# A change to a kernel

A Trainium2 kernel in Tile. Each change is traced through the code before it is run; then its result is given, and at the end why.

## The inputs

From the reference program:

~~~python
D_MODEL = 1024
BATCH = 1
SEQ = 512
DEPTH = 2
HEAD_DIM = 64
MIX_WIDTH = D_MODEL
ATT_Q_HEADS = (MIX_WIDTH // 2) // HEAD_DIM
ATT_KV_HEADS = 2
ATT_GROUP = ATT_Q_HEADS // ATT_KV_HEADS
ATT_WIDTH = ATT_Q_HEADS * HEAD_DIM
ATT_KV_WIDTH = ATT_KV_HEADS * HEAD_DIM
WINDOW = 128
BLOCK = 128
RWKV_HEADS = (MIX_WIDTH // 4) // HEAD_DIM
RWKV_WIDTH = RWKV_HEADS * HEAD_DIM
DECAY_LORA = 64
ICLR_LORA = 64
GATE_LORA = 128
RWKV_GN_EPS = 64e-5
CONV_WIDTH = MIX_WIDTH - ATT_WIDTH - RWKV_WIDTH
CONV_K = 3
ATT_PROJ_WIDTH = ATT_WIDTH + 2 * ATT_KV_WIDTH
RWKV_SIZES = (RWKV_WIDTH, RWKV_WIDTH, RWKV_WIDTH, DECAY_LORA, ICLR_LORA, GATE_LORA)
RWKV_PROJ_WIDTH = 3 * RWKV_WIDTH + DECAY_LORA + ICLR_LORA + GATE_LORA
CONV_PROJ_WIDTH = 3 * CONV_WIDTH
PROJ_WIDTH = ATT_PROJ_WIDTH + RWKV_PROJ_WIDTH + CONV_PROJ_WIDTH
D_FF = 2816
N_MOD = 9
EPS = 1e-6
kernel_name = "hymba_style_hybrid_swa_rwkv7_shortconv_macaron_adaln"
_drawn_inputs = setup_inputs
def setup_inputs(seed: int = 0) -> dict:
    key = jax.random.key(seed)
    ks = iter(jax.random.split(key, 32))
    nrm = lambda shape, s: jax.random.normal(next(ks), shape, jnp.float32) * s
    L, D = DEPTH, D_MODEL
    return {
        'x': nrm((BATCH, SEQ, D), 1.0),
        'c': nrm((BATCH, D), 1.0),
        'w_ada': nrm((L, D, N_MOD * D), 0.1 * D ** -0.5),
        'b_ada': nrm((L, N_MOD * D), 0.01),
        'g_ffn1': 1.0 + nrm((L, D), 0.05),
        'w_ffn1_in': nrm((L, D, 2 * D_FF), D ** -0.5),
        'w_ffn1_out': nrm((L, D_FF, D), D_FF ** -0.5),
        'g_mix': 1.0 + nrm((L, D), 0.05),
        'w_mix_in': nrm((L, D, PROJ_WIDTH), D ** -0.5),
        'w_mix_out': nrm((L, MIX_WIDTH, D), MIX_WIDTH ** -0.5),
        'att_q_gain': 1.0 + nrm((L, HEAD_DIM), 0.05),
        'att_k_gain': 1.0 + nrm((L, HEAD_DIM), 0.05),
        'att_sinks': nrm((L, ATT_Q_HEADS), 1.0),
        'rwkv_mu': jax.random.uniform(next(ks), (L, RWKV_PROJ_WIDTH), jnp.float32),
        'rwkv_w0': jax.random.uniform(next(ks), (L, RWKV_WIDTH), jnp.float32, -6.0, -1.0),
        'rwkv_w_w2': nrm((L, DECAY_LORA, RWKV_WIDTH), 0.1 * DECAY_LORA ** -0.5),
        'rwkv_a0': nrm((L, RWKV_WIDTH), 0.1),
        'rwkv_a_w2': nrm((L, ICLR_LORA, RWKV_WIDTH), 0.1 * ICLR_LORA ** -0.5),
        'rwkv_g_w2': nrm((L, GATE_LORA, RWKV_WIDTH), GATE_LORA ** -0.5),
        'rwkv_k_k': 1.0 + nrm((L, RWKV_WIDTH), 0.1),
        'rwkv_k_a': 1.0 + nrm((L, RWKV_WIDTH), 0.1),
        'rwkv_r_k': nrm((L, RWKV_HEADS, HEAD_DIM), 0.1),
        'rwkv_gn_w': 1.0 + nrm((L, RWKV_WIDTH), 0.05),
        'rwkv_gn_b': nrm((L, RWKV_WIDTH), 0.01),
        'conv_w': nrm((L, CONV_K, CONV_WIDTH), CONV_K ** -0.5),
        'g_ffn2': 1.0 + nrm((L, D), 0.05),
        'w_ffn2_in': nrm((L, D, 2 * D_FF), D ** -0.5),
        'w_ffn2_out': nrm((L, D_FF, D), D_FF ** -0.5),
    }
def setup_inputs(seed=0):
    import zlib
    import numpy as np
    out = dict(_drawn_inputs(seed))
    spreads = {}
    factors = {'att_q_gain': 6.777,
     'att_k_gain': 7.327,
     'att_sinks': 12.419,
     'rwkv_w_w2': 8.0,
     'rwkv_a0': 3.526,
     'rwkv_a_w2': 3.645,
     'rwkv_gn_w': 3.338,
     'rwkv_gn_b': 8.0}
    for name, (base, spread) in spreads.items():
        noise = np.random.default_rng([zlib.crc32(name.encode()), seed]).standard_normal(out[name].shape)
        drawn = base * np.exp(spread * noise) if base else spread * noise
        out[name] = __import__('jax').numpy.asarray(drawn.astype(out[name].dtype))
    for name, factor in factors.items():
        out[name] = (out[name] * factor).astype(out[name].dtype)
    return out
~~~

## The kernel

This version passes the check below. Parts that the changes do not touch are left out, as marked.

~~~python
import math
from contextlib import ExitStack, contextmanager, nullcontext
import concourse.bass as bass
import concourse.tile as tile
from concourse import mybir
from concourse._compat import with_exitstack
F32 = mybir.dt.float32
F32R = mybir.dt.float32r
I32 = mybir.dt.int32
AF = mybir.ActivationFunctionType
ALU = mybir.AluOpType
AXL = mybir.AxisListType
ORDER = mybir.DependencyInfo(mybir.DependencyClass.Sync, mybir.DependencyReason.DATA)
P = 128
D = 1024
T = 512
L = 2
KD = D // P
FF = 2816
NF = FF // P
EPS = 1e-6
GN_EPS = 64e-5
NB = T // P
CH = 64
NC = T // CH
HB = math.exp(-0.5) / 2
BASE = 16
QE = False
TILES = ("key", "value", "q0", "q1", "q2", "q3", "lo", "k0", "r0", "v0", "c0", "u0", "o0", "k1", "r1", "v1", "gate", "c1", "u1", "o1")
STEPS = ("c0","w1","S00","x0","w1","C00","x1","c1","w1",4,"q0","q1",4,"q2","q3","D01","x2","x3","T0",4,"q4","q5","D02","x4","x5",4,"q6","q7",2,"T1",2,"u","D03","v","x6","x7","D11",2,"r","S10",1,"a0","a1","C10",1,"n0","n1","a2","l0","a3","l1","n2","n3",2,"S12","a4","l2","a5","l3",2,"C12","S13","n4","n5","a6","l4","a7","l5",2,"C13","n6","n7",1,"l6","l7",1)
PAD = 26
# ... lines 32 to 42 stand in the diff
    cols, n = {}, 0
    for name, w in spec:
        cols[name] = (n, n + w)
        n += w
    return cols, n
PAR, NPAR = _columns((
    ("b_ada", 72), ("g1", 8), ("gm", 8), ("g2", 8), ("qg", 1), ("kg", 1), ("sinks", 8),
    ("mu", 8), ("w0", 2), ("a0", 2), ("kk", 2), ("ka", 2), ("rk", 2), ("gnw", 2), ("gnb", 2),
    ("cw", 6),
))
CON, NCON = _columns((
    ("ident", P), ("bones", P), ("su", CH), ("iu", CH), ("diag", CH),
    ("lev0", CH), ("lev1", CH), ("i64", CH), ("mc", P), ("mp", P), ("mq", P),
))
@with_exitstack
def trunk_kernel(ctx, tc, ins, out, layers=L, phases=("ffn1", "mix", "ffn2")):
    nc = tc.nc
    PSUM = bass.MemoryType.PSUM
    const = ctx.enter_context(tc.tile_pool(name="const", bufs=1))
    small_ = ctx.enter_context(tc.tile_pool(name="small", bufs=2))
    hp_ = ctx.enter_context(tc.tile_pool(name="hres", bufs=1))
    wp = ctx.enter_context(tc.tile_pool(name="wp", bufs=3))
    hn0 = ctx.enter_context(tc.tile_pool(name="hn0", bufs=2))
    hnp = ctx.enter_context(tc.tile_pool(name="hnp", bufs=2 * KD - 2))
    hnp.tile([P, GAP // 4], F32, name="gap", tag="gap", bufs=1)
    sp = ctx.enter_context(tc.tile_pool(name="sp", bufs=2))
    ps = ctx.enter_context(tc.tile_pool(name="ps", bufs=4, space=PSUM))
    dram = ctx.enter_context(tc.tile_pool(name="dram", bufs=1, space=bass.MemoryType.DRAM))
    tt, stt, ts = nc.vector.tensor_tensor, nc.vector.scalar_tensor_tensor, nc.vector.tensor_scalar
    act, mm = nc.scalar.activation, nc.tensor.matmul
    def E(name="e", dt=F32):
        return sp.tile([P, T], dt, name=name, tag="e", bufs=4)
    BANKS = ("mm", "r0", "r1", "x")
    turn = [0]
    def psum(shape, name, tag="x"):
        return ps.tile(shape, F32, name=name, tag=tag, bufs=2)
    def psmm(tags=("mm",)):
        turn[0] += 1
        return psum([P, T], "ps_mm", tags[turn[0] % len(tags)])
    def mm3(acc, w, k, x, sl, start, stop):
        wH, wL, xH, xL = w[0][:, k], w[1][:, k], x[0][:, sl], x[1][:, sl]
        mm(acc, wH, xH, start=start, stop=False)
        mm(acc, wH, xL, start=False, stop=False)
        mm(acc, wL, xH, start=False, stop=stop)
    def mm6(acc, w, k, x, start, stop):
        for n, (a, b) in enumerate(((0, 0), (0, 1), (1, 0))):
            for sl in HALVES:
                mm(acc[:, sl], w[a][:, k], x[b][:, sl], start=start and n == 0 and sl is HALVES[0], stop=stop and n == 2, skip_group_check=True)
    def split(hi, lo, src):
        nc.scalar.copy(hi, src)
        return nc.vector.tensor_sub(lo, src, hi.bitcast(F32))
    def rows_of(k, names):
        pool = hnp if k else hn0
        return tuple(pool.tile([P, T], F32R, name=n, tag="hn") for n in names)
    ALL = slice(0, T)
# ... lines 98 to 136 left out
    todo = [(l, i, k) for l in range(layers) for i in range(9) for k in range(KD)][2 * KD :]
    def ada_dot(out_, w, crep):
        stt(w, w, 1.0, crep, ALU.mult, ALU.mult, accum_out=out_)
    silu_c = []
    def ada_plan(plan, bufs, crow):
        begun, last, done, rows = {}, [], [0], {}
        for p, own in plan:
            last.extend((p, b, todo.pop(0)) for b in own)
        def load(p):
            for n in range(done[0], len(last)):
                q, b, (l, i, k) = last[n]
                if n in rows or q > p + 1 or any(last[m][1] == b for m in range(done[0], n)):
                    continue
                rows[n] = bufs[b]
                nc.gpsimd.dma_start(bufs[b], ins["wadaT"][l, i, k])
        def dot(p, behind=None):
            n = done[0]
            if n == len(last) or last[n][0] != p:
                return
            l, i, k = last[n][2]
            if (l, i) not in mod:
                mod[l, i] = const.tile([P, KD], F32, name=f"mod{l}_{i}")
            k0 = begun.setdefault((l, i), k)
            with tc.issue_after(behind.ins) if behind else nullcontext():
                ada_dot(mod[l, i][:, k : k + 1], rows[n], crow[0])
                if k == KD - 1 or n == len(last) - 1:
                    v = mod[l, i][:, k0 : k + 1]
                    tt(v, v, prm(l, "b_ada")[:, i * KD + k0 : i * KD + k + 1], ALU.add)
            done[0] += 1
            load(p)
        return load, dot
# ... lines 168 to 181 left out
    def norm(l, g, ish, isc, ss, whole_=False):
# ... lines 183 to 187 left out
        def stats(sl):
# ... lines 189 to 192 left out
            act(r, pt, AF.Sqrt, bias=vals["eps"], scale=1.0 / D)
# ... lines 194 to 229 left out
    def projector(srcs, hn, tags, pts=None, ahead=0, ready=None):
# ... lines 231 to 234 left out
        if pts is None:
# ... lines 236 to 238 left out
            for sl in (first_, second_):
                for k in range(KD):
                    for w, pt in zip(ws, pts):
                        mm3(pt[:, sl], w, k, hn[k], sl, k == 0 and sl is first_, k == KD - 1 and sl is second_)
                    yield
        else:
            ws.extend(None for _ in pts)
# ... lines 246 to 257 left out
    def residual(pt, i, gate, ss, sl=ALL):
        done = stt(h[i][:, sl], pt, gate[:, i : i + 1], h[i][:, sl], ALU.mult, ALU.add)
        add_ss(ss, i, sl)
        return done
    def last_residual(pt, i, gate, ss, sl):
        residual(pt, i, gate, None, sl)
        return None if ss is None else square(i, sl)
    HAND = {mybir.EngineType.DVE, mybir.EngineType.Activation}
    def close(tiles, gate, ss, steps, raws):
        stats, spread, apply, low, ahead = steps
        lo_, hi_ = HALVES
        def run(pt, seq, sl, first, at=()):
            for n, (w, k, x) in enumerate(seq):
                mm3(pt, w, k, x, sl, first and n == 0, n == len(seq) - 1)
                for m, f in at:
# ... lines 273 to 281 left out
        with tc.manual_schedule(engines=HAND):
            for i, pt, rest, seq in tiles:
                first = pt is None
                pt = bank() if first else pt[:, : T // 2]
                run(pt, rest, lo_, first)
                into_ss(half(i, pt, lo_), lo_)
            (i, _, _, seq), (i2, _, _, seq2) = tiles
# ... lines 289 to 307 left out
    def ffn(l, w_in, w_pair, w_s, hn, im, ss, upcoming, then, ready, first=None, late=None):
# ... lines 309 to 312 left out
        with tc.tile_pool(name="act", bufs=1) as ap_:
            com = {n: tuple(ap_.tile([P, 4, H2], F32R, name=x, tag="com", bufs=8) for x in ("comH", "comL")) for n in ("P1", "P2", "T3", "T4")}
            ap_.tile([P, (512 - GAP) // 4], F32, name="gap", tag="gap")
            R = [ap_.tile([P, 2, 2, T], F32, name="raw", tag="raw", bufs=NU) for _ in range(NU)]
            spare = [R[-2][:, 0], R[-2][:, 1], R[-1][:, 0], R[-1][:, 1]]
            flat = lambda x: x.rearrange("p i t -> p (i t)")
            n_first = 4 if first else 2
            tiles = (t for t in projector([w_in[l, j, g] for j in range(2 * n_first) for g in range(2)], hn, BANKS[:3], first, 1, ready) if t is not None)
            waiting, done, after, low = [], [None], [None], [None]
# ... lines 322 to 340 left out
            def combine(name):
                tags = {"P1": "first", "P2": "sum1", "T3": "first"} if first else {"P1": "crep", "P2": "sum1", "T3": "crep"}
# ... lines 343 to 367 left out
            crow = []
            load_rows, dot_ = ada_plan(list(DOTS[l, im].items()), [flat(R[n // 2][:, n % 2]) for n in range(4, 4 + 8)], crow)
            def begin_rows():
                crow.append(ap_.tile([P, D], F32, name="crow", tag="crep", bufs=1))
                nc.sync.dma_start(crow[0], silu_c[0])
            def dots(behind, p):
                dot_(p, behind)
            def pair_in(p):
                load_rows(p)
                A = lambda g, kh: w_pair[l, p, g, kh]
                turns = ("r0", "r1") if p % 2 else ("r1", "r0")
                pD, pF, pG = (psum([P, 2, H2], n, t) for n, t in zip(("ps_d", "ps_f", "ps_g"), ("mm",) + turns))
                X = R[p // 2][:, p % 2]
                half_ = lambda n: E(n).rearrange("p (i t) -> p i t", i=2)
                alone, second_ = p == n_first == 2, p == n_first + 1 == 3
                S = raw(A(1, 0), ("sum0", "sum1")[p % 2], after_="a00")
# ... lines 384 to 389 left out
                a00 = raw(A(0, 0), ("first", "third")[p % 2], "a00")
# ... lines 391 to 402 left out
                for f in waiting:
                    done[0] = f()
                waiting.clear()
                dots(done[0], p)
# ... lines 407 to 423 left out
                mark = tt(S, S, a01, ALU.add)
                dots(mark, p)
# ... lines 426 to 428 left out
                mark = tt(s2, pF, s2, ALU.add)
                act(s2, s2, AF.Silu)
                dots(mark, p)
                third = hl(a00)
                prod(pD, third, T3, False)
                mark = tt(up, pD, up, ALU.add)
                dots(mark, p)
                tt(X[:, :, hi_], up, s2, ALU.mult)
                mark = corner(X)
                dots(mark, p)
# ... lines 439 to 443 left out
                waiting.append(rest)
# ... lines 445 to 448 left out
            def sum_of(u):
                n, src = 4 * size[u], [w_s[l, 1, kh, :, tall[u]].rearrange("p k m c -> p (k m) c") for kh in range(2)]
                if u < 5:
                    S_[u] = ap_.tile([P, KD, P], F32, name="sum", tag=("sum1", "third", "crep", "first", "sum0")[u], bufs=1)
# ... lines 453 to 457 left out
            def out_product(rest):
# ... lines 459 to 461 left out
                pD, pF, pG = ([psum([P, 2, H2], n, t) for _ in range(2)] for n, t in (("ps_d", "x"), ("ps_f", "mm"), ("ps_g", "r0")))
# ... lines 463 to 467 left out
                def load(name, u):
# ... lines 469 to 502 left out
                    elif name == "A3":
                        if u < 5:
                            w = ap_.tile([P, KD, P], F32, name="sum", tag=("sum1", "third", "crep", "first", "sum0")[u], bufs=1)
# ... lines 506 to 517 left out
                def weights(name, u):
# ... lines 519 to 525 left out
                    at = 0
                    for m, w in enumerate(ready_.pop((name, u))):
# ... lines 528 to 530 left out
                        split(*(x[:, at : at + n] for x in pair), w)
                        at += n
# ... lines 533 to 615 left out
                def step(t):
# ... lines 617 to 626 left out
                    for _ in unit(t):
# ... lines 628 to 642 left out
                def update(q, ms):
                    pt = plan[q][2]
                    half, sl, _ = plan[q][4][0]
# ... lines 646 to 653 left out
                def nothing(t):
                    for _ in unit(t):
                        pass
                with tc.manual_schedule(engines=HAND):
                    load("W", 1)
                    prepare(end - 2)
                    ahead(0, early[0], True)
                    prepare(end - 1)
                    ahead(1, early[1], True)
                    nothing(end - 2)
                    nothing(end - 1)
                    update(5, range(4))
                    prepare(end)
                    sqs = squares(hi_, range(4))
                    total(sqs, hi_)
                    nothing(end)
                    ahead(2, early[2], True)
                    prepare(end + 1)
                    nothing(end + 1)
                    stats(hi_)
                    load("W", 3)
                    prepare(end + 2)
                    nothing(end + 2)
                    spread(hi_)
                    prepare(end + 3)
                    nothing(end + 3)
                    nothing(end + 4)
                    apply(hi_, range(4))
                    for n, m in enumerate(unit(len(units) - 1)):
                        update(6, (m,))
                        sqs = squares(lo_, (m,))
                        if n < 3:
                            apply(hi_, range(4 + n, 5 + n))
                        total(sqs, lo_)
                    stats(lo_)
                    if silu:
                        act(E("none")[:, :1], vals["eps"], AF.Silu)
                    apply(hi_, range(7, KD))
                    spread(lo_)
                    apply(lo_, range(KD))
                    ahead(3, early[3], True)
                    lead[0] = (hi_, lo_)
                    low_()
                    return ()
            when = dict(zip((9, 11, 12, 13, 14, 15) if first else range(6), (0, 1, "P1", "P2", "T3", "T4")))
            beside = lambda m: m in when and (combine if type(when[m]) is str else whole)(when[m])
            for p in range(NP):
                if p < n_first:
                    X = R[p // 2][:, p % 2]
                    for i in range(2):
                        j = 2 * p + i
                        pg = next(tiles)
                        beside(2 * j)
                        pu = next(tiles)
                        if j == 1 and not first:
                            load_rows(1)
# ... lines 710 to 715 stand in the diff
                            up = E("up")
                            tt(s, pg, rstd, ALU.mult)
                            act(s, s, AF.Silu, bias=bias[:, 2 * j : 2 * j + 1])
                            stt(up, pu, -1.0, rstd, ALU.mult, ALU.mult)
                            mark = stt(X[:, i], up, bias[:, 2 * j + 1 : 2 * j + 2], s, ALU.subtract, ALU.mult)
                        else:
                            act(s, pg, AF.Silu)
                            mark = stt(X[:, i], s, -1.0, pu, ALU.mult, ALU.mult)
                        if i:
                            mark = corner(X)
                        beside(2 * j + 1)
                        if first:
                            for _ in range(5 - i if p == 1 else 3):
                                dots(mark, p)
                else:
                    if not crow:
                        begin_rows()
                    after[0] = loads[-2] if p <= n_first + 1 else None
                    pair_in(p)
                    after[0] = None
            return out_product(waiting.pop())
    def mix(l, hn, ss, mp, then, ready):
        wi, wo1, wo2 = ins["wmi"], ins["wmo1"], ins["wmo2"]
        def small(name, w, bufs=2):
            return mp.tile([P, w], F32, name=name, tag=name, bufs=bufs)
        def pair(name):
            return rows_of(name != "y4", (name + "H", name + "L"))
        def S(q, name, shape=(P, T)):
            return mp.tile(list(shape), F32, name=f"{name}{q}", tag=f"s{q}", bufs=8)
        def U(q, name, shape):
            return mp.tile(shape, F32, name=f"{name}{q}", tag=f"u{q}", bufs=4)
        def EQ(q, name):
            return mp.tile([P, T], F32, name=name, tag=f"e{q}", bufs=2)
        def EA(name):
            return mp.tile([P, T], F32, name=name, tag="ea", bufs=3)
        def A(name):
            return mp.tile([P, T], F32, name=name, tag="att", bufs=2)
        def headsum(src, name, tag="x"):
            pt = psum([P, T], name, tag)
            mm(pt, cst("bones"), src, start=True, stop=True)
            return pt
        def behind(m, other):
            if other is not None:
                tc.add_manual_dep(m.ins, other.ins.name, ORDER, reason="neighbours on the array run together")
        chunks = lambda t: t.rearrange("p (c t) -> p c t", t=CH)
        blocks = lambda t: t.rearrange("p (b c) -> p b c", c=P)
        lw = mp.tile([P, 2 * P], F32, name="lw", tag="lw")
        nc.sync.dma_start(lw, ins["lora"][l])
        mu, cwp = prm(l, "mu"), prm(l, "cw")
        cm = small_.tile([P, KD], F32, name="cm", tag="cg")
        ts(cm, mod[l, 5], 1.0, None, ALU.add)
        done = set()
        k_, r_, v_, yr = {}, {}, {}, {}
        got = {}
# ... lines 770 to 773 left out
        def products():
# ... lines 775 to 798 left out
            own = [U(1, n, [P, D]) for n in ("crow", "wada", "wada", "wada")]
            load_rows, dot = ada_plan([(n, (n % 3,)) for n in range(len(MIX_DOTS))], own[1:], own)
            nc.gpsimd.dma_start(own[0], silu_c[0])
            load_rows(1)
            for name in TILES:
# ... lines 804 to 833 left out
                    if len(sqs) == 4:
                        yield
                        pq = psum([P, T], "ps_q")
                        with tc.manual_schedule(engines={mybir.EngineType.PE}):
                            for i in range(4):
                                mm(pq[32 * i : 32 * i + 32], cst("bones")[:, CH - 16 : CH + 16], sqs[i], start=True, stop=True)
                        qs = EA("qsum")
                        nc.scalar.copy(qs, pq)
                        yield
                        pq = psum([P, NB, P], "ps_qt")
                        for b in range(NB):
                            nc.tensor.transpose(pq[:, b], qs[:, b * P : (b + 1) * P], cst("ident"))
                        act(rq.rearrange("p (b i g) -> p b i g", i=4, g=2), pq.rearrange("p b (i g r) -> p b i g r", i=4, g=2)[:, :, :, :, 0], AF.Sqrt, bias=vals["eps64"])
                        nc.vector.reciprocal(rq, rq)
                elif name == "lo":
                    got["lo"] = shifted(pt, 6, S(1, "lo"))
                    act(got["lo"][:64], got["lo"][:64], AF.Tanh)
                elif kind in into:
                    into[kind][q] = shifted(pt, {"r": 0, "k": 2, "v": 4}[kind] + q, S(q, kind))
                elif name == "gate":
                    gd = shifted(pt, 7, mp.tile([P, T], F32, name="gd", tag="gd"))
                    act(gd, gd, AF.Tanh, scale=0.5)
                    ts(gd, gd, 0.5, 0.5, ALU.mult, ALU.add)
                    got["gd"] = gd
                elif kind == "c":
                    cc = EA("conv_c")
                    nc.scalar.copy(cc, pt)
                    conv[q] = cc
                elif kind == "u":
                    u = EA("conv_u")
                    tt(u, pt, conv[q], ALU.mult)
                    cv = mp.tile([P, T], F32, name="conv_y", tag="cv", bufs=1) if q == 0 else EA("conv_y")
                    ts(cv, u, cwp[:, 4 + q : 5 + q], None, ALU.mult)
                    stt(cv[:, 1:], u[:, : T - 1], cwp[:, 2 + q : 3 + q], cv[:, 1:], ALU.mult, ALU.add)
                    stt(cv[:, 2:], u[:, : T - 2], cwp[:, q : q + 1], cv[:, 2:], ALU.mult, ALU.add)
                    conv[q] = cv
                else:
                    cv = conv[q]
                    tt(cv, pt, cv, ALU.mult)
                    yc.append(cv)
                if name in MIX_DOTS:
                    dot(MIX_DOTS.index(name), got["moved"])
                if seen >= {"key", "value", "q0", "q1", "q2", "q3"}:
                    done.add("att")
                for q in range(2):
                    if seen >= {"lo", f"k{q}", f"r{q}", f"v{q}"}:
                        done.add(f"rwkv{q}")
            xs = [pair(f"y{k}") for k in range(6)]
            for k in (4, 5):
                split(*xs[k], yc[k - 4])
            done.add("in")
            while "ya" not in done:
                yield "stuck"
# ... lines 887 to 899 stand in the diff
                last.append((i, load_w(wo1[l, i], KD, None, hl), psmm()))
            got["last"] = last
            for i, w, pt in last:
                for n, k in enumerate((4, 0, 1, 2, 3, 5)):
                    mm3(pt[:, : T // 2], w, k, xs[k], HALVES[0], n == 0, False)
                    if n % 2:
                        yield
        def rwkv(q):
            R = f"r{q}"
            c1 = slice(q, q + 1)
            cw = slice(q * P, (q + 1) * P)
            lo = got["lo"]
            pw, pa = (psum([P, T], n, R) for n in ("ps_w", "ps_a"))
            with tc.manual_schedule(engines={mybir.EngineType.PE}):
                for sl in HALVES:
                    for pt, r in ((pw, rows[0]), (pa, rows[1])):
                        mm(pt[:, sl], lw[r, cw], lo[r, sl], start=True, stop=True, skip_group_check=True)
            yield 1.7
            kp = prm(l, "kk")[:, c1]
            sq = EQ(q, "kksq")
            act(sq, k_[q], AF.Square, scale=kp)
            d0 = EQ(q, "decay")
            act(d0, pw, AF.Tanh, bias=got["w0h"][:, c1], scale=0.5)
            act(d0, d0, AF.Exp, bias=vals["nhb"], scale=-HB)
            a_ = S(q, "a")
            act(a_, pa, AF.Tanh, bias=got["a0h"][:, c1], scale=0.5)
            pk = headsum(sq, "ps_kk", R)
            yield 0.9
            ts(a_, a_, 0.5, 0.5, ALU.mult, ALU.add)
            Pt = S(q, "P")
            for c in range(NC):
                cs = slice(c * CH, (c + 1) * CH)
                nc.vector.tensor_tensor_scan(Pt[:, cs], d0[:, cs], zero, 1.0, ALU.mult, ALU.add)
            pc = small(f"pc{q}", NC)
            nc.vector.tensor_copy(pc, Pt[:, CH - 1 :: CH])
            rn = EQ(q, "rn")
            ts(rn, pk, 1e-24, None, ALU.max)
            act(rn, rn, AF.Sqrt)
            iP = S(q, "iP")
            nc.vector.reciprocal(iP, Pt)
            nc.vector.reciprocal(rn, rn)
            kk = S(q, "kk")
            stt(kk, k_[q], kp, rn, ALU.mult, ALU.mult)
            t = EQ(q, "k2")
            ts(t, a_, -1.0, prm(l, "ka")[:, c1], ALU.add, ALU.mult)
            k2 = k_[q]
            stt(k2, t, 1.0, k2, ALU.add, ALU.mult)
            bo = S(q, "bonus")
            stt(bo, r_[q], prm(l, "rk")[:, c1], k2, ALU.mult, ALU.mult)
            pb = headsum(bo, "ps_bo", R)
            yield 0.9
            AR = U(q, "AR", [P, 2, NC, CH])
            tt(AR[:, 0, :, 1:], chunks(Pt)[:, :, : CH - 1], chunks(kk)[:, :, 1:], ALU.mult)
            nc.vector.tensor_copy(AR[:, 0, :, 0], chunks(kk)[:, :, 0])
# ... lines 954 to 960 left out
            def pairs(src, name, other):
                M = U(q, name, [P, 2, NB, 2, CH])
                pts = [psum([P, NB, 2, CH], "ps_c", R) for _ in range(2)]
# ... lines 964 to 1002 left out
            AX = U(q, "AX", [P, 2, NB, 2, CH])
# ... lines 1004 to 1043 left out
            X = S(q, "X", (P, 2, NB, CH))
# ... lines 1045 to 1047 left out
                    for b in range(NB):
                        for c in range(2):
                            mm(pt[rows[c], e, b], lhs[rows[c], e, b], rhs[rows[c], e, b], start=True, stop=True)
                return pt
            for lev in range(2):
                px = each("ps_x", LT, T_)
                tt(X, px, rep2(f"lev{lev}", NB), ALU.mult)
                yield 1.3
                if lev == 0:
                    p1 = each("ps_t", TT, X)
                    tt(T_, T_, p1, ALU.subtract)
                    yield 1.3
                p2 = each("ps_tt", X, TT)
                tt(TT, TT, p2, ALU.subtract)
                yield 1.3
            Wn = AX.rearrange("p e b a t -> p e b (a t)")
            for e in range(2):
                pt = psum([P, NB, P], "ps_w2", R)
                for b in range(NB):
                    for c in range(2):
                        mm(pt[rows[c], b], TT[rows[c], e, b], Wn[rows[c], e, b], start=True, stop=True)
                other = nc.scalar.mul(Wn[:, e], pt, -1.0)
                yield 1.1
            GT = chunks(S(q, "GT"))
            N = chunks(S(q, "N"))
            pgs = [psum([P, 2, NB, CH], "ps_gn", R) for _ in range(2)]
            ce = [(c, e) for c in range(2) for e in range(2)]
            with tc.manual_schedule(engines={mybir.EngineType.PE}):
                for b in range(NB):
                    for c, e in ce:
                        m = mm(pgs[c][rows[e], 0, b], Wn[rows[c], e, b, :CH], beN[rows[c], b, rows[e]], start=True, stop=True)
                        behind(m, other)
                    for c, e in ce:
                        mm(pgs[c][rows[e], 1, b], kaN[rows[c], b, rows[e]], vN[rows[c], b, rows[e]], start=True, stop=False)
                    for c, e in ce:
                        mm(pgs[c][rows[e], 1, b], beN[rows[c], b, rows[e]], Wn[rows[c], e, b, CH:], start=False, stop=True)
            for c, pg in enumerate(pgs):
                tt(GT[:, c::2], pg[:, 0], rep("i64", NB), ALU.add)
                other = tt(N[:, c::2], pg[:, 1], pc[:, c::2].unsqueeze(2).to_broadcast([P, NB, CH]), ALU.mult)
            yield 2.2
            St = S(q, "St", (P, NC, CH))
            nc.vector.tensor_copy(St[:, 1], N[:, 0])
            RT = S(q, "RT")
            y = S(q, "y")
            pos = [psum([P, 2, NB, CH], "ps_o", R) for _ in range(2)]
            with tc.manual_schedule(engines={mybir.EngineType.PE}):
                for b in range(NB):
                    for c, e in ce:
                        m = mm(pos[c][rows[e], 0, b], Wn[rows[c], e, b, :CH], B_[rows[c], e, b, 1], start=True, stop=True)
                        behind(m, other)
                    for c, e in ce:
                        mm(pos[c][rows[e], 1, b], Wn[rows[c], e, b, CH:], B_[rows[c], e, b, 1], start=True, stop=False)
                    for c, e in ce:
                        mm(pos[c][rows[e], 1, b], vN[rows[c], b, rows[e]], K_[rows[c], e, b, 1], start=False, stop=True)
            for c, po in enumerate(pos):
                tt(chunks(RT)[:, c::2], po[:, 0], AR[:, 1, c::2], ALU.add)
                nc.scalar.copy(chunks(y)[:, c::2], po[:, 1])
            yield 2.2
            for c in range(1, NC - 1):
                pt = psum([P, CH], "ps_s", R)
                for e in range(2):
                    mm(pt[rows[e]], GT[rows[e], c], St[rows[e], c], start=True, stop=True)
                stt(St[:, c + 1], pt, pc[:, c : c + 1], N[:, c], ALU.mult, ALU.add)
                yield 0.6
            pt = psum([P, NC, CH], "ps_ys", R)
            for c in range(1, NC):
                for e in range(2):
                    mm(pt[rows[e], c], St[rows[e], c], RT[rows[e], c * CH : (c + 1) * CH], start=True, stop=True)
            tt(chunks(y)[:, 1:], chunks(y)[:, 1:], pt[:, 1:], ALU.add)
            yield 1.2
            sq = EQ(q, "gnsq")
            act(sq, y, AF.Square)
            pv = headsum(sq, "ps_v", R)
            rs = EQ(q, "gnrs")
            act(rs, pv, AF.Sqrt, bias=vals["gneps"], scale=1.0 / CH)
            nc.vector.reciprocal(rs, rs)
            stt(y, y, prm(l, "gnw")[:, c1], rs, ALU.mult, ALU.mult)
            stt(y, y, prm(l, "gnb")[:, c1], bo, ALU.add, ALU.add)
            yield 0.9
            if q == 0:
                got["gw"] = mp.tile([P, 2 * P], F32, name="gw", tag="lw")
                nc.sync.dma_start(got["gw"], ins["gw2"][l])
            while "gd" not in got:
                yield 0.0
            pg = psum([P, T], "ps_g", R)
            mm(pg, got["gw"][:, cw], got["gd"], start=True, stop=True)
            tt(y, y, pg, ALU.mult)
            yr[q] = y
            yield 0.9
        def attention():
            kt, V, qr, rq = got["kt"], got["V"], got["qr"], got["rq"]
            snk = prm(l, "sinks").rearrange("p (i g) -> p g i", g=2)
            def scores(b):
                qs = slice(b * P, (b + 1) * P)
                both = [mp.tile([P, 4, P], F32, name="Sc", tag="Sc", bufs=2) for _ in range(2)]
                if b == 0:
                    for Sc in both:
                        nc.gpsimd.memset(Sc, -1e30)
                for i0 in (0, 2):
                    pts = [psum([P, 2, 2, P], "ps_sc") for _ in range(2)]
                    with tc.manual_schedule(engines={mybir.EngineType.PE}):
                        for i in range(2):
                            for g, pt in enumerate(pts):
                                if b:
                                    m = mm(pt[:, i].rearrange("p a c -> p (a c)"), qr[rows[g], i0 + i, qs], kt[rows[g], (b - 1) * P : (b + 1) * P], start=True, stop=True)
                                else:
                                    m = mm(pt[:, i, 1], qr[rows[g], i0 + i, qs], kt[rows[g], qs], start=True, stop=True)
                                behind(m, free[0])
                    for Sc, pt in zip(both, pts):
                        if b:
                            nc.scalar.copy(Sc[:, i0 : i0 + 2], pt[:, :, 0])
                        free[0] = nc.vector.copy_predicated(Sc[:, i0 : i0 + 2], rep("mq", 2).bitcast(I32), pt[:, :, 1])
                    yield 1.0
# ... lines 1161 to 1204 left out
            done.add("ya")
        prod = products()
        live, waiting = {}, {"rwkv0": lambda: rwkv(0), "rwkv1": lambda: rwkv(1), "att": attention}
# ... lines 1208 to 1218 left out
        while more or live:
            for n in [n for n in waiting if n in done]:
                live[n] = waiting.pop(n)()
            if more and not live:
                product_step()
            for n in list(live):
                cost = next(live[n], None)
                if cost is None:
                    del live[n]
# ... lines 1228 to 1241 left out
        for n in range(2):
            w = load_w(wo2[l, n], 6)
            for d in range(3):
# ... lines 1245 to 1248 left out
                residual(pt, i, cm, ss)
# ... lines 1250 to 1252 left out
        return close([(i, pt, seq(w, (6, 7)), seq(w, (4, 0, 1, 2, 3, 5, 6, 7))) for i, w, pt in got["last"]], cm, ss, steps, (None, None))
# ... lines 1254 to 1264 left out
    def begin(pool):
# ... lines 1266 to 1272 left out
        def fetch(i, m):
            wa[i, m] = pool.tile([P, 2, D], F32, name="wada", tag="wada", bufs=6)
# ... lines 1275 to 1321 left out
        def warm(n):
            for _ in range(n):
                mm(pw.rearrange("p (a b) -> p a b", b=P), ones_r, wide, start=True, stop=True)
        warm(3)
        crep = pool.tile([P, D], F32, name="crep", tag="crep")
# ... lines 1327 to 1331 left out
        silu_c.append(dram.tile([P, D], F32, name="silu_c", tag="silu_c", bufs=1))
# ... lines 1333 to 1341 left out
        with tc.manual_schedule(engines=HAND | {mybir.EngineType.PE}):
# ... lines 1343 to 1350 left out
            def turned():
# ... lines 1352 to 1355 left out
                act(r, pt, AF.Sqrt, bias=vals["eps"], scale=1.0 / D)
# ... lines 1357 to 1368 left out
            for step in STEPS:
                if type(step) is int:
                    for _ in range(step):
                        product()
                elif step[0] == "w":
                    warm(int(step[1:]))
                elif step[0] == "x":
                    split(*xs[int(step[1])], h[int(step[1])])
                elif step[0] == "c":
                    c_row(int(step[1]))
                elif step[0] == "q":
                    square_(int(step[1]))
                elif step[0] == "T":
                    total(int(step[1]))
                elif step == "u":
                    turned()
                elif step == "r":
                    spread()
                elif step[0] in "anl":
                    normed(step[0], int(step[1]))
                elif step == "v":
                    nc.vector.reciprocal(r, r)
                else:
                    {"S": sums, "C": columns, "D": dots}[step[0]](int(step[1]), int(step[2]))
        nc.sync.dma_start(silu_c[0], crep)
        pt = psum([P, T], "ps_brow")
        with tc.manual_schedule(engines={mybir.EngineType.PE}):
            for n in range(2):
                for c in range(4):
                    k = 4 * n + c
                    mm(pt[32 * c : 32 * c + 32].rearrange("p (n c) -> p n c", c=P), col["sh0"][:, k : k + 1].to_broadcast([P, 32]), w4[:, :, k], start=n == 0, stop=n == 1)
        brow = E("brow")
        nc.scalar.copy(brow, pt)
        pt = psum([P, 4], "ps_bias")
        for n in range(4):
            mm(pt[:, n : n + 1], brow[:, n * P : (n + 1) * P], part, start=True, stop=True)
        bias = small_.tile([P, 4], F32, name="bias", tag="bias", bufs=1)
        nc.vector.tensor_copy(bias, pt)
        return hn, pts, (rstd, bias)
    with tc.tile_pool(name="first", bufs=1) as fp:
        hn, first, late = begin(fp)
    ready = None
    for n, (l, p) in enumerate(seq):
        im = what[p][1]
        nss = new_ss() if n + 1 < len(seq) else None
        nxt, ws = [], []
        def then():
            if nss is None:
                return [lambda *_: None] * 5
            nhn, scale, *steps = normed(n + 1, nss)
            nxt.append(nhn)
            scale()
            srcs = first_weights(n + 1)
            return steps + [lambda k, raw, here=False: ws.append(load_w(srcs[k], KD, raw, None, here))]
        if p == "mix":
            with tc.tile_pool(name="mix", bufs=1) as mp:
                marks = mix(l, hn, nss, mp, then, ready)
        else:
            w = "w1" if p == "ffn1" else "w2"
# ... lines 1428 to 1433 stand in the diff
    c = np.ascontiguousarray
    a["xT"] = c(i["x"][0].T).reshape(KD, P, T)
    a["cT"] = c(i["c"].reshape(KD, P).T)
    wT = i["w_ada"].reshape(L, D, 9, KD, P).transpose(0, 2, 3, 4, 1)
    a["wadaT"] = c(wT)
    wN = i["w_ada"][0].reshape(KD, P, 9, 4, 2 * P).transpose(2, 3, 1, 0, 4).reshape(9, 4, P, 2, D)
    wR = wT[0].reshape(9, 4, 2, P, D).transpose(0, 1, 3, 2, 4)
    a["wa0"] = c(np.stack([np.stack([(wR if f"D{j}{m}" in STEPS else wN)[1 - j, m] for m in range(4)]) for j in range(2)]))
    a["crep"] = c(np.broadcast_to(i["c"].reshape(1, D), (P, D)))
    for n, w in (("w1", "w_ffn1_in"), ("w2", "w_ffn2_in")):
        a[n + "i"] = c(i[w].reshape(L, KD, P, 2, NF, P)[:, :, :, :, :8].transpose(0, 4, 3, 2, 1, 5))
        wp = i[w].reshape(L, 2, 4, P, 2, NF // 2, 2, P).transpose(0, 5, 4, 1, 3, 6, 2, 7)
        a[n + "p"] = c(wp.reshape(L, NF // 2, 2, 2, P, KD, P))
    for n, w in (("w1s", "w_ffn1_out"), ("w2s", "w_ffn2_out")):
        a[n] = c(i[w].reshape(L, NF // 2, 2, P, 2, 4, P).transpose(0, 4, 2, 3, 1, 5, 6))
    pairs = np.concatenate([np.r_[g * CH : (g + 1) * CH] for t in range(4) for g in (t, 4 + t)])
    rw = lambda j: np.r_[768 + j * P : 768 + (j + 1) * P]
    cv = lambda j: np.r_[1792 + j * P : 1792 + (j + 1) * P]
    cols_ = {"key": np.r_[512:640], "value": np.r_[640:768], "lo": rw(6), "gate": rw(7)}
    cols_.update({f"q{j}": pairs[j * P : (j + 1) * P] for j in range(4)})
    for j in range(2):
        cols_.update({f"r{j}": rw(j), f"k{j}": rw(2 + j), f"v{j}": rw(4 + j), f"c{j}": cv(2 + j), f"u{j}": cv(4 + j), f"o{j}": cv(j)})
    order = [cols_[n] for n in TILES]
    wm = i["w_mix_in"][:, :, np.concatenate(order)]
    a["wmi"] = c(wm.reshape(L, KD, P, 20, P).transpose(0, 3, 2, 1, 4))
    wo = i["w_mix_out"]
    w1 = wo[:, np.concatenate([pairs, np.r_[768:1024], np.r_[512:768]])]
    a["wmo1"] = c(w1.reshape(L, KD, P, KD, P).transpose(0, 3, 2, 1, 4))
    w2 = wo[:, 512:768, : 6 * P].reshape(L, 2, P, 2, 3, P)
    a["wmo2"] = c(w2.transpose(0, 3, 2, 4, 1, 5).reshape(L, 2, P, 6, P))
    a["lora"] = c(np.concatenate([i["rwkv_w_w2"], i["rwkv_a_w2"]], axis=1))
    a["gw2"] = c(i["rwkv_g_w2"])
    def cols(v, n):
        return v.reshape(L, n, P).transpose(2, 0, 1)
    def twice(v):
        return np.concatenate([v, v], axis=1).T[:, :, None]
    sinks = i["att_sinks"][:, [0, 4, 1, 5, 2, 6, 3, 7]]
    a["par"] = c(np.concatenate([
        cols(i["b_ada"], 72), cols(i["g_ffn1"], 8), cols(i["g_mix"], 8), cols(i["g_ffn2"], 8),
        twice(i["att_q_gain"]), twice(i["att_k_gain"]), np.broadcast_to(sinks[None], (P, L, 8)),
        cols(i["rwkv_mu"], 8), cols(i["rwkv_w0"], 2), cols(i["rwkv_a0"], 2), cols(i["rwkv_k_k"], 2),
        cols(i["rwkv_k_a"], 2), cols(i["rwkv_r_k"].reshape(L, 256), 2), cols(i["rwkv_gn_w"], 2),
        cols(i["rwkv_gn_b"], 2), cols(i["conv_w"].reshape(L, 768), 6),
    ], axis=2))
    r, s = np.arange(P)[:, None], np.arange(P)[None, :]
    u, v = r % CH, np.arange(CH)[None, :]
    def lower(k, u, v):
        return (u >> (k + 1) == v >> (k + 1)) & ((u >> k) & 1 == 1) & ((v >> k) & 1 == 0)
    con = [r == s, r // CH == s // CH, u < v, u <= v]
    con += [u // BASE == v // BASE, lower(4, u, v), lower(5, u, v)]
    con += [u == v, r <= s, r > s, s <= r]
    a["con"] = c(np.concatenate([np.asarray(x, np.float32) for x in con], axis=1))
    return a
def kernel(**inputs):
# ... lines 1488 to 1497 left out
    return np.ascontiguousarray(res.results[0]["out"].reshape(D, T).T)[None]
~~~

## The check

Each version is built for the chip and then run in the instruction-level simulator with its race detector on. The run must end, and the outputs must be finite and agree with the reference within bounds. A version can fail by a data race, a semaphore race, a deadlock, NaN or inf, wrong values, a read of memory that it has not written, or a refusal by the build. The simulator fills memory that was never written with NaN and refuses most reads of bytes that still belong to an earlier tile. Tile gives a tile its slot at its first write; tiles of one tag take their slots in the order in which the code first writes them, while other ready work may be reordered; a deadlock over slots is found when the kernel is built.

## Change 1, to the kernel above

~~~diff
--- before.py
+++ after.py
@@ -32,11 +32,12 @@
 GAP = 448
 GROUPS = ((0, 12), (12, 22))
 DOTS = {
-    (0, 0): {1: (0, 1, 2, 3, 4, 5, 6, 7), 2: (0, 1, 2, 3, 0), 3: (1, 2, 3), 4: (0, 1, 2, 3, 1), 5: (4, 5, 6, 7), 6: (4, 5, 6, 7), 7: (4, 5, 6, 7), 8: (5, 6, 7, 5), 9: (6, 7, 6), 10: (7, 7)},
-    (0, 6): {2: (0, 1, 2, 3), 3: (4, 5, 6, 7), 4: (2, 3, 4, 5), 5: (6, 7, 2, 3), 6: (5, 6, 7, 4), 7: (5, 6, 7, 4), 8: (5, 6, 7, 5), 9: (6, 7, 6), 10: (7, 7)},
-    (1, 6): {2: (0, 1), 3: (4, 5), 4: (2, 3), 5: (6, 7)},
+    (0, 0): {1: (0, 1, 2, 3, 4, 5, 6, 7), 2: (0, 1, 2, 3, 0), 4: (1, 2, 3), 5: (4, 5, 6, 7), 6: (4, 5, 6, 7), 7: (4, 5, 6, 7), 8: (5, 6, 7), 9: (6, 7), 10: (7,)},
+    (0, 6): {2: (0, 1, 2, 3), 3: (4, 5, 6, 7), 4: (2, 3, 4, 5), 5: (6, 7, 2, 3), 6: (5, 6, 7, 4), 7: (5, 6, 7, 4), 8: (5, 6, 7), 9: (6, 7), 10: (7,)},
+    (1, 6): {2: (0, 1), 3: (4, 5), 4: (2, 3)},
 }
 DOTS[1, 0] = DOTS[0, 6]
+LATE_DOTS = 8
 MIX_DOTS = ("q1", "q2", "q3", "lo", "k0", "r0")
 RWKV_WORK, ATT_WORK, FILL_WORK = 29.8, 15.2, 129.6
 def _columns(spec):
@@ -710,6 +711,8 @@
                         if first and not crow:
                             begin_rows()
                             load_rows(0)
+                        if first and j == 6:
+                            load_rows(3)
                         s = E("silu")
                         if first and j < 2:
                             rstd, bias = late
@@ -887,13 +890,23 @@
             for k in range(4):
                 split(*xs[k], qr[:, k])
             got["xs"] = xs
+            late = []
             for i in range(KD - 2):
+                if not late and "rwkv0" not in live and "rwkv0" not in waiting:
+                    late = [U(0, n, [P, D]) for n in ("crow", "wada", "wada", "wada")]
+                    load_late, late_dot = ada_plan([(n, (n % 3,)) for n in range(LATE_DOTS)], late[1:], late)
+                    nc.gpsimd.dma_start(late[0], silu_c[0])
+                    load_late(1)
+                    at = iter(range(LATE_DOTS))
                 w = load_w(wo1[l, i, :, :6], 6)
                 pt = psmm()
                 for k in (4, 5, 0, 1, 2, 3):
                     mm6(pt, w, k, xs[k], k == 4, k == 3)
                     yield
-                residual(pt, i, cm, None)
+                mark = residual(pt, i, cm, None)
+                if late and i > 0:
+                    for n, _ in zip(at, range(2 if i < KD - 3 else LATE_DOTS)):
+                        late_dot(n, mark)
             last = []
             for i in (6, 7):
                 hl = tuple(mp.tile([P, KD, P], F32R, name=x, tag="u0", bufs=4) for x in ("wH", "wL"))
@@ -1428,6 +1441,7 @@
             marks = ffn(l, ins[w + "i"], ins[w + "p"], ins[w + "s"], hn, im, nss, first_weights(n + 1) if nss else (), then, ready, first, late if first else None)
         first = None
         hn, ready = (nxt[0], (ws, marks)) if nxt else (None, None)
+        print("LEFT", n, len(todo))
 def lay_out(i):
     import numpy as np
     a = {}
~~~

### Trace

1. The diff, hunk by hunk.
 - `DOTS[0, 0]`, `DOTS[0, 6]` (also `DOTS[1, 0]`) and `DOTS[1, 6]`: fewer ada rows per pair, same eight row buffers inside `R`. `LATE_DOTS = 8` is new.
 - ffn loop: `load_rows(3)` at `j == 6` when `first`; gpsimd DMAs into the row buffers.
 - `products()`: four `U(0, ...)` tiles of tag `u0` (bufs=4), a second `ada_plan`, and `late_dot` calls after `residual`. These touch `mod` tiles in `const`.
 - A `print` after each phase.

2. Do the row totals still empty `todo`? It holds 2·9·8 − 16 = 128 rows.
 - Old: 42 + 6 + 33 + 33 + 6 + 8 = 128.
 - New `(0,0)`: 8+5+3+4+4+4+3+2+1 = 34. New `(0,6)` and `(1,0)`: 4·6+3+2+1 = 30 each. New `(1,6)`: 6.
 - With 6 + 8 in each mix: 34 + 14 + 30 + 30 + 14 + 6 = 128. The plan balances, provided every late row is really computed.

3. Which rows fall to the late dots? Counting from `(0,2)` k=0, the first ffn takes 34: modulations 2, 3, 4, 5 whole, and k=0,1 of 6. `cm` needs `mod[l, 5]`, complete at row 31. The six `MIX_DOTS` finish `(0,6)`. The eight late rows are exactly `(0,7)`, k=0..7. In layer 1, ffn1 covers rows 78 to 107, the mix dots 108 to 113, and the late dots 114 to 121: `(1,7)` k=2..7 and `(1,8)` k=0,1. So `mod[0, 7]` of the following ffn2 depends wholly on the late dots.

4. Are the ffn row buffers safe with the new tables? Buffer b is `R[n//2][:, n%2]` with n = b+4, the same bytes as X of pair b+4.
 - Pair 4 writes b0 and now uses rows in 1, 2, 3. Pair 5 writes b1 and uses 4 to 7. Pair 8 writes b4 and uses 5, 6, 7. Pair 10 writes b6 and uses 7.
 - No row sits in the buffer that its own pair writes.

5. Is the row of pair 4 loaded before its dot? Pair 3 now owns nothing. After pair 2's five dots, `load(2)` admits only `q <= 3`, so nothing of pair 4 is fetched there. At j=6, p=3, `load_rows(3)` admits q ≤ 4: items 13, 14, 15 into b1, b2, b3. The dots of pair 2 have six calls for five rows, so `done[0]` is 13 and no earlier pending item blocks these buffers. X of pair 3 is `R[1][:, 1]`, another tile. At pair 3, `last[13][0]` is 4, so `dot` returns. This place closes on `if n == len(last) or last[n][0] != p:`.

6. Do the `u0` tiles fit? `[P, D]` is 4096 bytes a partition, as are AR `[P, 2, NC, CH]` and the `wH`/`wL` tiles `[P, KD, P]`. The code order on `u0` is the tiles of `rwkv(0)`, then the four late tiles, then four `hl` tiles. The late ones are made only when `"rwkv0" not in live and "rwkv0" not in waiting`, so the accessors of `rwkv(0)` are already traced. Each group of four waits for the release of the previous four. `hl` needs the late dots to be over, and those depend on the `residual` marks of i ≤ 5, which do not need `hl`. No cycle shows.

7. Operands of the late dots: the `stt` on VectorE has two SBUF tensors starting at partition 0 and an accumulator output `[P, 1]`, the same form as the mix dots. `mark.ins` exists, since `residual` returns `done`. `late[0]` holds the `silu_c` row before use, as Tile orders the DMA against the read. Two SBUF inputs in one quadrant fit what the Trainium skill's VectorE page asks for.

8. Run the late loop by hand. `at = iter(range(LATE_DOTS))`, and per i: `for n, _ in zip(at, range(2 if i < KD - 3 else LATE_DOTS)):`. KD − 3 = 5, so the count is 2 for i=1..4 and 8 for i=5. `zip` asks its first iterator before its second. Suppose `late` is made at i=0.
 - i=1: `at` gives 0, range gives 0: `late_dot(0, mark)`. `at` gives 1: `late_dot(1, mark)`. Then `at` gives 2, range is empty, and `zip` stops. The 2 has been taken and is lost.
 - i=2: `at` gives 3 and 4; 5 is lost.
 - i=3: `at` gives 6 and 7; then `at` is empty.
 - i=4 and i=5: nothing.

9. Does a lost index matter, or does `dot` merely take the next row? `ada_plan` is given `(n, (n % 3,))`, so `last[n][0]` equals n, and `dot(p)` returns unless `last[done[0]][0] == p`.
 - `late_dot(0)`: `done[0]` 0 → 1. `late_dot(1)`: 1 → 2.
 - `late_dot(3)`: `last[2][0]` is 2, not 3: return. 4, 6 and 7 return likewise.
 So only two of eight rows are computed, and `done[0]` stays 2. The bias add needs `k == KD - 1 or n == len(last) - 1`; neither occurs.

10. Does any start time of `late` avoid it? Made at i=1, 2, 3 or 4, the first trip still has `range(2)` and loses index 2. Made at i=5, `range(8)` takes all eight, because `at` ends first. Not made at all, `mod[0, 7]` would never exist. Which i applies rests on the pacing lines left out (1208 to 1218, 1228 to 1241). Output products wait for `"ya"`, `rwkv0` starts after `v0`, the tenth of twenty tiles, and the spread of two dots over i=1..4 is laid out for an early start. A start at exactly i=5, in both layers, is the only good case.

11. Follow the effect. `todo.pop(0)` has already removed all eight rows at plan time, so no later plan recomputes them. `mod[0, 7]` is a fresh `[P, KD]` tile of `const`; the two dots write columns 0 and 1. Columns 2 to 7 get no writer. `norm(l, g, ish, isc, ss, ...)` for the following ffn2 takes the shift and scale of that phase; its body is left out, but modulations 6 and 7 are the only ones between the mix gate, `mod[l, 5]`, and the ffn2 gate. That read covers all eight columns, six of them never written and NaN-filled in the simulator. Columns 0 and 1 also lack `b_ada`.

12. Does anything fail earlier? The first ffn closes in steps 4 and 5, and the late tiles in step 6. The leftover loads write rows 0, 1 and 2 into their tiles; row 2 is simply never read. The `print` is harmless. No race or cycle was found, and the build has no reason to refuse a partly written tile in the lines shown.

13. Weighing: the `zip` loss follows from the printed code for every start of `late` but i=5. The forecast is that the version fails at the layer 0 ffn2 scale, by reading columns 2 to 7 of `mod[0, 7]`, which nothing wrote. The same event would show as NaN spreading onward, which is the runner-up; the unwritten read comes first.

Verdict before the run: it reads memory that it has not written, or goes out of bounds (chance of passing: 6 in 100).

### Result

The version read memory that it had not written, or went out of bounds.

~~~text
RuntimeError: Attempt to read data for sbuf tensor mod0_7_7124 (id: 780) accessed memory that's partially uninitialized
~~~

## Trying a fix

Steps 8 to 11 of the trace already found this: `zip` draws from `at` before its `range(2)` ends, so index 2 is lost and `mod0_7` keeps unwritten columns, the "partially uninitialized" read. A repair can draw the count first; no other printed `zip` shares an iterator.

~~~diff
--- before.py
+++ after.py
@@ -906,5 +906,5 @@
                 mark = residual(pt, i, cm, None)
                 if late and i > 0:
-                    for n, _ in zip(at, range(2 if i < KD - 3 else LATE_DOTS)):
+                    for _, n in zip(range(2 if i < KD - 3 else LATE_DOTS), at):
                         late_dot(n, mark)
             last = []
~~~

The count now ends the trip before `at` is asked, so the indices come as 0 to 7 and the trip at i=5 takes any remainder. Each `late_dot(n)` meets `last[done[0]][0] == n`, and all eight rows get product and bias. New are the row reloads into the three buffers from row 3 on, which wait on earlier dots only. The left risks are a late tile set in layer 1 that is never made, and values or races that the NaN read hid. Chance of passing: 84 in 100.

The patched version passed the check.

The run confirms that the swapped `zip` arguments let all late rows through, in both layers, with outputs within bounds; the patched version was not run on a chip. The patch cures the fault: each index reaches `late_dot` once, in order, no ordering is added and no part of the change is given up. The start condition, `load_rows(3)` and the new tables passed only together, so none of them is proven alone.

## Why change 1 failed

The rule is Python's: `zip` asks its arguments from left to right, and what it has taken from an earlier one is lost when a later one is empty. An iterator shared between trips therefore belongs after the bounded range.

Before the change no index was handed over this way: every row of `todo` was dotted under its pair number `p` or the position of its name in `MIX_DOTS`, and repeated calls resumed at `done[0]`.

The fault is in the program, not only in the simulator's check: the code leaves six columns of the modulation holding whatever bytes were there (not run on a chip).

The trace in hindsight. Step 8 decided it, with step 9. The recounts hold: 128 rows before and after, late rows 40 to 47 of `todo` giving modulation 7 of layer 0, two of eight columns written.

Step 10 left the start trip open because the pacing lines are left out. The partly written `mod0_7` settles that in layer 0 it was not i=5, where all eight rows run, and that the late tiles were made. Step 11 inferred the reader from the left-out norm; the tensor name supports it. The patched version passed with only the `zip` line changed, so no second fault showed.

To carry over. When a change shares one iterator across repeated `zip` calls, check which argument is asked first, since an iterator placed before the bounded range loses an element each time the range ends first. Then check whether the consumer, as `dot` does here, silently skips out-of-step indices.
